# A change to a kernel

A Trainium2 kernel in raw Bass. Each change is traced through the code before it is run; then its result is given, and at the end why.

## The inputs

From the reference program:

~~~python
D_MODEL = 1024
BATCH = 1
SEQ = 1024
DEPTH = 1
D_MIX = 2 * D_MODEL
D_CONV = D_MIX // 2
D_LRU = D_MIX - D_CONV
CONV_GROUPS = 8
LRU_HEADS = 8
LRU_HEAD_DIM = D_LRU // LRU_HEADS
CONV_KERNEL = 31
SHORT_CONV = 4
LRU_C = 8.0
D_IN = 3 * D_CONV + 2 * D_LRU
EPS = 1e-6
GRID_W = 64
CTX_LEN = 256
N_MIXERS = 2
M_HEADS = 4
M_DV = D_MODEL // M_HEADS
M_DK = M_DV // 2
M_CHUNK = 128
M_PROJ = 2 * M_HEADS * M_DK + 2 * M_HEADS * M_DV + 4 * M_HEADS
F_GROUPS = 8
F_GROUP_DIM = D_MODEL // F_GROUPS
FFN_DIM = 2816
CONV_W = 3
_drawn_inputs = setup_inputs
def setup_inputs(seed=0):
    out = dict(first_inputs(seed))
    for name, value in second_inputs(seed + 1).items():
        if name != "x":
            out[name + "_2"] = value
    return out
def setup_inputs(seed=0):
    import zlib
    import numpy as np
    out = dict(_drawn_inputs(seed))
    spreads = {}
    factors = {'dw_b': 3.961,
     'cln_b': 6.651,
     'pw2_b': 3.675,
     'br': 8.0,
     'bi': 5.924,
     'ffn_conv_b_2': 7.823}
    for name, (base, spread) in spreads.items():
        noise = np.random.default_rng([zlib.crc32(name.encode()), seed]).standard_normal(out[name].shape)
        drawn = base * np.exp(spread * noise) if base else spread * noise
        out[name] = __import__('jax').numpy.asarray(drawn.astype(out[name].dtype))
    for name, factor in factors.items():
        out[name] = (out[name] * factor).astype(out[name].dtype)
    return out
~~~

## The kernel

This version passes the check below. Parts that the changes do not touch are left out, as marked.

~~~python
from contextlib import ExitStack
import concourse.bass as bass
from concourse import mybir
F32 = mybir.dt.float32
F32R = mybir.dt.float32r
ALU = mybir.AluOpType
ACT = mybir.ActivationFunctionType
ds = bass.ds
P = 128
EPS = 1e-6
BIG = 1e30
GRID = 64
def block_pair_kernel(nc, A, out):
    x, ctx = A["x"][0], A["ctx_2"][0]
    SEQ, D = x.shape
    CTX = ctx.shape[0]
    KD = D // P
    NT = SEQ // P
# ... lines 19 to 22 left out
    KF = FFN // P
    HEADS, DK, DV = 4, P, D // 4
# ... lines 25 to 31 left out
    VW = DV + 1
# ... lines 33 to 73 left out
    with ExitStack() as ctxs:
# ... lines 75 to 80 left out
        def share(total, *events):
            at_count = 0
            for name, n in events:
                shared[name] = (total, at_count)
                at_count += n
# ... lines 86 to 98 stand in the diff
                sems[name] = sem(name)
            return sems[name]
        BEGIN_AT_ONE = ("ada_used", "ada_summed", "cs_free0", "cs_free1", "res_free0", "res_free1", "msum_ok", "xs_ok",
                        "ri_ps", "lru_out", "lru_y", "vpad_ok", "cs_out", "proj_out0", "proj_out1", "h_out0", "h_out1",
                        "ffn_conv", "ffn_silu", "act_sb",
                        "cs_sb", "ada_sb", "p_ok", "num_free", "yT_free0", "yT_free1", "low_sb0", "low_sb1", "act_out", "bx", "h_sb0", "h_sb1")
        def at(name, n):
            return ev(name), n + (1 if name in BEGIN_AT_ONE else shared.get(name, (name, 0))[1])
        XH = sb("XH", [P, KD, SEQ], F32R)
        XL = sb("XL", [P, KD, SEQ], F32R)
# ... lines 109 to 113 left out
        B1 = sb("B1", [P, KD, SEQ])
        B2 = sb("B2", [P, KD, SEQ])
        VP = SEQ + 32
        LP = SEQ + 4
        SCR = sb("SCR", [P, VP + LP + 5 * SEQ])
# ... lines 119 to 122 left out
        avg = sb("avg", [P, P])
# ... lines 124 to 127 left out
        SC = sb("SC", [P, 9, KD])
# ... lines 129 to 137 left out
        PS = [ctxs.enter_context(nc.psum_tensor(f"PS{b}", [P, SEQ], F32)) for b in range(4)]
        vpad = SCR[:, 0:VP]
        lxpad = SCR[:, VP:VP + LP]
        T = [SCR[:, 0:SEQ], SCR[:, VP:VP + SEQ]] + [SCR[:, VP + LP + SEQ * n:VP + LP + SEQ * (n + 1)] for n in range(5)]
# ... lines 142 to 151 left out
        PIECE = 4 * P
        PIECES = 3 * D // PIECE
        mod_in = [B1[:, 4 * h:4 * h + 4, :].rearrange("p a (b n) -> p (a b) n", n=PIECE) for h in range(2)]
        MOD_PS = PS[2][:, SEQ // 2:SEQ // 2 + 3 * KD]
# ... lines 156 to 187 left out
        NCOL = 3 * 2 * HEADS
        COLS = b1[:, end:end + NCH * NCOL].rearrange("p (c n) -> p c n", n=NCOL)
        ECOL = b2[:, end:end + NCH * 4 * HEADS].rearrange("p (c n) -> p c n", n=4 * HEADS)
        ROWS = b2[0:NCOL, n_loaded + HQ:n_loaded + HQ + ALL]
# ... lines 192 to 197 left out
        taken = [sem("psum_taken0"), sem("psum_taken1")]
# ... lines 199 to 208 left out
        G2, G3 = Product(KD), Product(KD)
# ... lines 210 to 213 left out
        G5 = Product(KD)
        G6 = Product(2 * KF)
        down = [(k, min(KD, KF - k)) for k in range(0, KF, KD)]
        G7 = [Product(KD) for _ in down]
# ... lines 218 to 233 left out
            def link(self, ins):
                self.sig(ins)
                self.wait()
        def bc(a, n):
            return a.rearrange("p (h o) -> p h o", o=1).to_broadcast([a.shape[0], a.shape[1], n])
        def recurrence(eng, prepare, heads, step=None, steps=0):
# ... lines 240 to 262 left out
        def _(sp):
# ... lines 264 to 275 left out
            for q in range(PIECES):
# ... lines 277 to 279 left out
                if q == 1:
                    sp.wait_ge(*at("xT_sb", NT))
                    sp.dma_start(xT_d.rearrange("(k p) t -> p k t", p=P), B2[:]).then_inc(ev("xT_out"), 16)
# ... lines 283 to 292 left out
            def ada_load(j, half):
                sp.wait_ge(*at("ada_summed", 2 * j + half))
                sp.dma_start(b2[:, 0:3 * D].rearrange("p (k n) -> p k n", k=KD),
                             ada_w.rearrange("(k p) n -> p k n", p=P)[:, :, ds(6 * P * j + 3 * P * half, 3 * P)]).then_inc(ev("ada_in"), 16)
# ... lines 297 to 301 left out
            def l1_loads(j, stores):
# ... lines 303 to 306 left out
                else:
                    sp.wait_ge(*at("ctxT_sb", 1))
                    sp.dma_start(ctxT_d.rearrange("(k p) t -> p k t", p=P),
                                 SCR[:, VP:VP + 2 * SEQ].rearrange("p (k t) -> p k t", k=KD)).then_inc(ev("ctxT_out"), 16)
# ... lines 311 to 336 left out
            with sp.Fori(0, KD // 2) as i:
# ... lines 338 to 340 left out
            for s in range(2):
                unit(G3.U + s, s, cols_of(w_out, 0, KD, s * P))
# ... lines 343 to 349 left out
            with sp.Fori(0, KD // 2 - 1) as i:
                for s in range(2):
                    unit(G3.U + 2 + 2 * i + s, s, cols_of(w_out, 0, KD, 2 * P * i + (2 + s) * P))
                    sp.wait_ge(*at(f"res_free{s}", i + 1))
                    sp.dma_start(T[s], xT_d[ds(2 * P * i + (2 + s) * P, P), :]).then_inc(ev(f"res_in{s}"), 16)
            def proj_unit(t, s):
                unit(GxG.U + t, (GxG.U + s) % 2, cols_of(m_in_w, 0, KD, MP - P if isinstance(t, int) and t == 0 else t * P + -P))
            def proj_store(t, s, ctx=False):
                sp.wait_ge(*at("proj_sb", t + 1))
                c0 = 0 if ctx else CTX
# ... lines 360 to 366 stand in the diff
            proj_store(0, 0, True)
            W = ALL // 16
            sp.wait_ge(*at("proj_out0", 16))
# ... lines 370 to 376 stand in the diff
            proj_store(1, 1)
            for t in range(4, 6):
                proj_unit(t, t % 2)
# ... lines 380 to 385 left out
            for t in range(6, Q_TILES + 3):
                proj_unit(t, t % 2)
                proj_store(t - 2, t % 2)
            first = Q_TILES + 1
            with sp.Fori(0, KV_TILES // 2) as i:
                for u in range(2):
                    s = (first + u) % 2
                    proj_unit(2 * i + (first + u + 2), s)
                    proj_store(2 * i + (first + u), s, True)
            first += KV_TILES
            with sp.Fori(0, KD // 2 - 1) as i:
                for u in range(2):
                    s = (first + u) % 2
                    proj_unit(2 * i + (first + u + 2), s)
# ... lines 400 to 490 left out
        def _(pool):
            step = Chain(pool, "pool_step")
            tt = nc.gpsimd.tensor_tensor
            def low(U, slot, kc=KD):
                pool.wait_ge(hi_done, U + 1)
                tt(wl[slot][:, 0:kc, :], raw[slot][:, 0:kc, :], wh[slot][:, 0:kc, :].bitcast(F32), ALU.subtract).then_inc(lo_done, 1)
            pool.sem_inc(lo_done, 2)
            nc.gpsimd.memset(ident[:], 0.0).then_inc(step.sem, 1)
            nc.gpsimd.memset(avg[:], 1.0 / D).then_inc(step.sem, 1)
# ... lines 500 to 515 left out
            nc.gpsimd.memset(msum_t, 0.0).then_inc(ev("msum_zero"), 1)
            nc.gpsimd.memset(vpad[:, 0:TAPS - 1], 0.0).then_inc(ev("pads_zero"), 1)
            nc.gpsimd.memset(lxpad[:, 0:SHORT - 1], 0.0).then_inc(ev("pads_zero"), 1)
            def conv_sum(j):
                pool.wait_ge(*at("conv_ok", j + 1))
                pool.wait_ge(*at("msum_ok", j))
                pool.wait_ge(*at("msum_zero", 1))
                tt(msum_t, msum_t, B1[:, ds(j, 1), :].rearrange("p a t -> p (a t)"), ALU.add).then_inc(ev("msum_ok"), 1)
            def l1_pool(j, summed):
# ... lines 525 to 537 left out
                low(U + 6, 0)
# ... lines 539 to 543 left out
                pool.wait_ge(*at("pads_zero", 2))
                tt(vpad[:, TAPS - 1:TAPS - 1 + SEQ], vc_t, sg_t, ALU.mult).then_inc(ev("vpad_ok"), 1)
            l1_pool(0, False)
            with pool.Fori(1, KD) as j:
                l1_pool(j, True)
            low(G1a.U + 1, (G1a.U + 1) % 2)
# ... lines 550 to 552 left out
            def low_tiles(g, n=None):
                n = n or g.n
                if n >= 2:
                    with pool.Fori(0, n // 2) as i:
                        for s in range(2):
                            low(g.U + 1 + 2 * i + s, (g.U + 1 + s) % 2)
                if n % 2:
                    low(g.U + n, (g.U + n) % 2)
            low(G1a.U + 2, (G1a.U + 2) % 2)
            conv_sum(KD - 1)
            for i in range(2, 4):
                low(G1a.U + 1 + i, (G1a.U + 1 + i) % 2)
            low_tiles(G1b)
            low_tiles(G2)
# ... lines 567 to 579 stand in the diff
                m = M[d]["slots"][slot]
                pool.wait_ge(*at("w_ok", 2 * j + (2 * NC + d + 1)))
                pool.wait_ge(*at("dc_ps", HEADS * 2 * j + HEADS * (2 * NC + d - 1)))
                tt(M[d]["q2"], m["q"], m["U"], ALU.mult).then_inc(ev("q2_ok"), 1)
            with pool.Fori(0, NT // 2) as i:
# ... lines 585 to 590 left out
                tt(o, o, bc(pvec("m_norm_g_2", KD), P), ALU.mult).then_inc(ev("gate_ok"), 1)
            def read_low(c, s):
                pool.wait_ge(*at("xh_r", c + 1))
                tt(XL[:, :, ds(P * c, P)], T[2 + s].rearrange("p (k t) -> p k t", k=KD),
# ... lines 595 to 600 stand in the diff
                for s in range(2):
                    read_low(2 * i + s, s)
                    gate(i + 1, s)
            read_low(NT - 2, 0)
            read_low(NT - 1, 1)
# ... lines 606 to 618 stand in the diff
                if not last:
                    low_tiles(G7[g])
# ... lines 621 to 627 stand in the diff
                        tt(T[0], T[0], T[3], ALU.add).then_inc(ev("zssq_ok"), 1)
        @block.scalar
        def _(act):
            step = Chain(act, "act_step")
# ... lines 632 to 642 left out
            def tiles(g, evac, opened=True, kc=KD, kc_next=KD):
                def pair(i, first, kcs):
                    for s in range(2):
                        if not first:
                            high_at(g.U + 1 + s, i, kcs[s])
                        elif s == 0:
                            high_at(g.U + 2, i, kcs[s])
                        if evac:
                            act.wait_ge(unit_used, 2 * i + (g.U + s + 3))
                            evac(2 * i + s, PS[(g.T + s) % 2], taken[(g.T + s) % 2])
                pair(0, opened, (kc, kc))
                if g.n // 2 > 2:
                    with act.Fori(1, g.n // 2 - 1) as i:
                        pair(i, False, (kc, kc))
                pair(g.n // 2 - 1, False, (kc, kc_next))
            for c in range(NT // 2):
                act.dma_start(B1[:, 2 * c:2 * c + 2, :], x[2 * P * c:2 * P * (c + 1), :].rearrange("(c p) d -> p c d", p=P)).then_inc(ev(f"x_in{c}"), 16)
# ... lines 660 to 682 left out
            def l1_act(j, opened=False):
# ... lines 684 to 695 left out
                f(lxpad[:, SHORT - 1:SHORT - 1 + SEQ], PS[0][:], ACT.Copy).then_inc(ev("lx_sb"), 1)
                act.wait_ge(*at("lx_sb", j + 1))
                act.sem_inc(taken[0], 1)
# ... lines 699 to 707 left out
                act.sem_inc(taken[1], 1)
# ... lines 709 to 716 left out
                f(sg_t, PS[0][:], ACT.Sigmoid).then_inc(taken[0], 1)
# ... lines 718 to 728 left out
                act.sem_inc(taken[1], 1)
# ... lines 730 to 752 left out
            for g, k0 in ((G1a, 0), (G1b, KD // 2)):
                tiles(g, lambda t, ps, tk: f(B2[:, ds(t + k0, 1), :].rearrange("p a t -> p (a t)"), ps[:], ACT.Copy).then_inc(tk, 1), g is G1a)
            second(G2)
            act.wait_ge(*at("var_ps", 1))
# ... lines 757 to 769 left out
            for k in range(KD):
                act.wait_ge(*at("yconv_ok", KD))
                act.wait_ge(unit_used, G2.end)
                f(XH[:, k, :], B1[:, k, :], ACT.Copy).then_inc(ev("xh_G3"), 1)
# ... lines 774 to 788 left out
            for k in range(KD):
                f(XCH[:, k, :], cn[:, k, :], ACT.Identity, scale=SC[:, 4, k:k + 1], bias=ADA[:, k, 1:2]).then_inc(ev("xh_c"), 1)
# ... lines 791 to 795 left out
            act.wait_ge(*at("stat1_ps", 1))
# ... lines 797 to 800 left out
            def proj(t, s, bias, ctx=False, fn=ACT.Identity):
# ... lines 802 to 809 left out
                act.sem_inc(taken[b], 1)
# ... lines 811 to 877 left out
            with act.Fori(0, NT // 2 - 1) as i:
# ... lines 879 to 885 left out
            def y_tiles(i, opened=False):
                if opened:
                    high_at(G5.U + 2, i)
                for s in range(2):
                    if not opened:
                        high_at(G5.U + 1 + s, i)
                    t = 2 * i + s
                    b = (G5.T + s) % 2
                    act.wait_ge(unit_used, 2 * i + (G5.U + s + 3))
                    f(B1[:, ds(t, 1), :].rearrange("p a t -> p (a t)"), PS[b][:], ACT.Copy).then_inc(ev("y_sb"), 1)
# ... lines 896 to 899 left out
                    act.sem_inc(taken[b], 1)
            y_tiles(0, True)
            with act.Fori(1, KD // 2) as i:
                y_tiles(i)
            second(G6)
            act.wait_ge(*at("stat2_ps", 1))
# ... lines 906 to 917 stand in the diff
                act.wait_ge(*at("h2_t", k + 1))
                if k == 0:
                    act.wait_ge(unit_used, G5.end)
                f(XH[:, k, :], T[2 + k % 2], ACT.Identity, bias=ADA[:, 3 * KD + k, 0:1]).then_inc(ev("xh_G6"), 1)
            def ffn_tile(j, opened=False, kc_next=KD):
                high_at(G6.U + 2 if opened else G6.U + 1, j)
# ... lines 924 to 930 left out
                act.sem_inc(taken[b], 1)
                if not opened:
# ... lines 933 to 937 left out
            with act.Fori(1, KF) as j:
                ffn_tile(j)
            n = 0
            for g, (k0, kc) in enumerate(down):
                second(G7[g], kc)
                for k in range(kc):
                    act.wait_ge(*at(f"act_in{n % 2}", 16 * (n // 2 + 1)))
                    if k == 0:
                        act.wait_ge(unit_used, (G6 if g == 0 else G7[g - 1]).end)
# ... lines 947 to 950 left out
                else:
                    for t in range(KD):
# ... lines 953 to 958 left out
                        f(T[3], B1[:, t, :], ACT.Square).then_inc(ev("zsq_ok"), 1)
            act.wait_ge(*at("stat4_ps", 1))
# ... lines 961 to 967 left out
        def _(pe):
            mm = nc.tensor.matmul
            def product(ps, w, kc, X, n, first=0):
# ... lines 971 to 973 left out
                for k in range(kc):
                    for W, Y in ((wh[w], XHt), (wl[w], XHt), (wh[w], XLt)):
                        for c in range(0, n, step_n):
                            last = mm(ps[:, c:c + step_n], W[:, k, :], Y[:, k, c:c + step_n], start=(seen == 0), stop=(seen == total - 1))
                        seen += 1
                return last
            def tile(U, slot, ps, tk, nth, kc=KD, X=(XH, XL), n=SEQ):
                pe.wait_ge(lo_done, U + 3)
                pe.wait_ge(tk, nth + 1)
                product(ps, slot, kc, X, n).then_inc(unit_used, 1)
            def opening(g, ready, kc=KD, before=0):
                pe.wait_ge(lo_done, g.U + 4)
                for s in range(2):
                    pe.wait_ge(taken[(g.T + s) % 2], (g.T + s) // 2 + 1)
                for k in range(kc):
                    pe.wait_ge(*at(ready, before + k + 1))
                    for s in range(2):
                        w, ps = (g.U + s) % 2, PS[(g.T + s) % 2]
                        for n, (W, Y) in enumerate(((wh[w], XH), (wl[w], XH), (wh[w], XL))):
                            for c in range(0, SEQ, 512):
                                last = mm(ps[:, c:c + 512], W[:, k, :], Y[:, k, c:c + 512], start=(k == 0 and n == 0), stop=(k == kc - 1 and n == 2))
                        if k == kc - 1:
                            last.then_inc(unit_used, 1)
# ... lines 997 to 1001 left out
            def stat(ps, src, event):
                for c in range(2):
                    last = mm(ps[:, 512 * c:512 * c + 512], avg[:], src[:, 512 * c:512 * c + 512], start=True, stop=True)
                last.then_inc(ev(event), 1)
            pe.sem_inc(unit_used, 2)
            pe.sem_inc(taken[0], 1)
            pe.sem_inc(taken[1], 1)
            pe.wait_ge(*at("consts", 3))
            for c in range(NT):
# ... lines 1011 to 1014 left out
                for k in range(KD):
                    last = nc.tensor.transpose(PS[c % 2][:, k * P:(k + 1) * P], B1[:, c, k * P:(k + 1) * P], ident[:])
                last.then_inc(ev("xT_ps"), 1)
            pe.wait_ge(*at("stage_in", 16 * len(stage_rows)))
            for t in range(NST):
                last = nc.tensor.transpose(PS[2][:, t * P:(t + 1) * P], SCR[:, t * P:(t + 1) * P], ident[:])
            last.then_inc(ev("stage_ps"), 1)
            pe.wait_ge(*at("diag", 1))
            for c in range(2):
                last = mm(PS[3][:, 512 * c:512 * c + 512], avg[:], T[3][:, 512 * c:512 * c + 512], start=True, stop=True)
            last.then_inc(ev("r_ps"), 1)
            pe.wait_ge(*at("ctxn", 1))
            pe.wait_ge(*at("xT_sb", NT))
            for c in range(NC):
                for k in range(KD):
                    last = nc.tensor.transpose(PS[c][:, k * P:(k + 1) * P], ctx_t[:, c, k * P:(k + 1) * P], ident[:])
            last.then_inc(ev("ctxT_ps"), 1)
            pe.wait_ge(*at("pv", 1))
            for q in range(PIECES):
                pe.wait_ge(*at("mod_sum", q + 1))
                for c in range(4):
                    last = mm(MOD_PS[:, 4 * q + c:4 * q + c + 1], T[4][:, PIECE * (q % 2) + c * P:PIECE * (q % 2) + (c + 1) * P], ones[:], start=True, stop=True)
                last.then_inc(ev("mod_sum_used"), 1)
            def ada(j, half):
                pe.wait_ge(*at("ada_summed", 2 * j + (half + 1)))
                for c in range(3):
                    for v in range(2):
                        last = mm(PS[3][:, 512 * half + 2 * c + v:512 * half + 2 * c + v + 1], ada_acc[:, v, c * P:(c + 1) * P], ones[:], start=True, stop=True)
                last.then_inc(ev("ada_used"), 1)
            def l1_pe(j, opened=False):
# ... lines 1045 to 1052 stand in the diff
                pe.wait_ge(*at("ada_sb", j))
                for c, ps in enumerate((PS[2], PS[3])):
                    for n, (W, Y) in enumerate(((wh[0], xsH), (wl[0], xsH), (wh[0], xsL))):
                        for h in range(0, SEQ, 512):
                            last = mm(ps[:, h:h + 512], W[:, c, :], Y[:, h:h + 512], start=(n == 0), stop=(n == 2))
                last.then_inc(unit_used, 1)
                pe.wait_ge(unit_used, U + 5)
                pe.sem_inc(ev("ri_ps"), 1)
                tile(U + 3, 1, PS[0], taken[0], 2 * j + 1)
                pe.wait_ge(*at("i_ok", j + 1))
                ada(j, 0)
                tile(U + 4, 0, PS[1], taken[1], 2 * j + 1)
                pe.wait_ge(lo_done, U + 5 + 3)
                pe.wait_ge(*at("r_ok", j + 1))
                product(PS[2], 1, KD, (XH, XL), SEQ).then_inc(unit_used, 1)
# ... lines 1068 to 1071 left out
            with pe.Fori(1, KD) as j:
# ... lines 1073 to 1078 left out
            stat(PS[2], msum_t, "mean_ps")
# ... lines 1080 to 1100 left out
            def proj_pairs(first, n, ctx):
                with pe.Fori(0, n // 2) as i:
                    for u in range(2):
                        t = first + u
                        b, w = (GxG.T + t) % 2, (GxG.U + t) % 2
                        if ctx:
                            pe.wait_ge(lo_done, 2 * i + (GxG.U + t + 3))
                            pe.wait_ge(taken[b], i + ((GxG.T + t) // 2 + 1))
# ... lines 1109 to 1113 left out
            DEN = PS[0][:, SEQ - HEADS:SEQ]
            pe.wait_ge(taken[0], (G5.T + 1) // 2 + 1)
            pe.wait_ge(taken[1], G5.T // 2 + 1)
            pe.wait_ge(*at("gate_rows_in", 16))
            for c in range(NCH):
                last = nc.tensor.transpose(PS[1][:, NCOL * c:NCOL * (c + 1)], ROWS[:, P * c:P * (c + 1)], ident[0:NCOL, 0:NCOL])
            last.then_inc(ev("cols_ps"), 1)
            def transposes(k, slot, d, seq):
# ... lines 1122 to 1130 left out
                for h in range(D // P):
                    last = nc.tensor.transpose(PS[1][:, h * P:(h + 1) * P], m["v"][:, h, :], ident[:])
                last.then_inc(ev("t_ps"), 1)
                if seq:
                    if not (isinstance(y, int) and y == 0):
                        pe.wait_ge(*at("p_ok", y))
                    for h in range(HEADS):
                        last = mm(PS[2][:, h * P:(h + 1) * P], m["k"][:, h, :], m["q"][:, h, :], start=True, stop=True)
                    last.then_inc(ev("s_ps"), 1)
            def heads(k, slot, d, seq):
# ... lines 1141 to 1144 left out
                if seq:
# ... lines 1146 to 1148 left out
                    for h in range(HEADS):
                        mm(DEN[:, h:h + 1], m["p"][:, h, :], m["va"][:, h, DV:VW], start=True, stop=False)
                        last = mm(DEN[:, h:h + 1], m["q2"][:, h, :], m["C"][:, h, DV:VW], start=False, stop=True)
                    last.then_inc(ev("den_ps"), 1)
                    pe.wait_ge(*at("num_free", HEADS * y))
                for h in range(HEADS):
                    if seq:
                        num = PS[3][:, DV * h:DV * (h + 1)]
                        mm(num, m["p"][:, h, :], m["va"][:, h, 0:DV], start=True, stop=False)
                        mm(num, m["q2"][:, h, :], m["C"][:, h, 0:DV], start=False, stop=True).then_inc(ev("num_ps"), 1)
                    if h >= 2:
                        pe.wait_ge(*at("c_ok", HEADS * x + (h - 1)))
                    elif not seq:
                        pe.wait_ge(*at("c_ok", HEADS * x))
                    elif h == 1:
                        pe.wait_ge(*at("rec_ok", y + 1))
                    mm(DC[h % 2], m["kw"][:, h, :], m["va"][:, h, :], start=True, stop=True).then_inc(ev("dc_ps"), 1)
# ... lines 1166 to 1168 left out
            with pe.Fori(0, NT // 2) as i:
                for s in range(2):
                    c = 2 * i + s
                    pe.wait_ge(*at("hn_ok", c + 1))
                    pe.wait_ge(*at(f"yT_free{s}", i))
                    for k in range(KD):
                        last = nc.tensor.transpose(PS[s][:, k * P:(k + 1) * P],
                                                   HN[s][:, k * P:(k + 1) * P], ident[:])
                    last.then_inc(ev("hT_ps"), 1)
            half = SEQ // 2
            pe.wait_ge(lo_done, G5.U + 4)
            for c in range(2):
# ... lines 1181 to 1187 stand in the diff
                            last = mm(ps[:, half * c:half * (c + 1)], W[:, k, :], Y[:, k, half * c:half * (c + 1)],
                                      start=(k == 0 and n == 0), stop=(k == KD - 1 and n == 2))
                    if c == 1:
                        last.then_inc(unit_used, 1)
# ... lines 1192 to 1199 stand in the diff
                opening(G7[g], "xl_G7", kc, k0)
# ... lines 1201 to 1208 stand in the diff
                    last = nc.tensor.transpose(PS[t % 2][:, k * P:(k + 1) * P], B1[:, k, t * P:(t + 1) * P], ident[:])
                last.then_inc(ev("out_ps"), 1)
        @block.vector
        def _(dve):
            step = Chain(dve, "dve_step")
            V = nc.vector
            def log1p(e, s, z, p):
                step.link(V.tensor_scalar(s, e, 2.0, None, ALU.add))
                step.link(V.reciprocal(s, s))
# ... lines 1218 to 1226 left out
            for c in range(NT):
                dve.wait_ge(*at("xT_ps", c + 1))
                V.tensor_copy(B2[:, :, c * P:(c + 1) * P], PS[c % 2][:].rearrange("p (k t) -> p k t", k=KD)).then_inc(ev("xT_sb"), 1)
            dve.wait_ge(*at("stage_ps", 1))
# ... lines 1231 to 1233 left out
            step.link(V.reciprocal(small[:, 2, 0:NT + NC], small[:, 1, 0:NT + NC]))
# ... lines 1235 to 1252 left out
            dve.wait_ge(*at("ctxT_ps", 1))
# ... lines 1254 to 1283 left out
            dve.wait_ge(*at("r_ps", 1))
# ... lines 1285 to 1288 left out
            for k in range(KD):
                if k >= 2:
                    dve.wait_ge(*at("xl_L1", k - 1))
                V.scalar_tensor_tensor(out=T[5 + k % 2], in0=B2[:, k, :], scalar=SC[:, 0, k:k + 1], in1=PS[3][:], op0=ALU.mult, op1=ALU.mult).then_inc(ev("h_t"), 1)
# ... lines 1293 to 1295 left out
            def short_conv(j):
                step.link(V.tensor_copy(PJd[:, TAPS:NJ], PJ[:, ds(j, 1), TAPS:NJ].rearrange("p a n -> p (a n)")))
                dve.wait_ge(*at("lx_sb", j + 1))
                dve.wait_ge(*at("pads_zero", 2))
                dve.wait_ge(*at("bx", j))
                step.link(V.tensor_scalar(xs_t, lxpad[:, 0:SEQ], PJd[:, TAPS + 1:TAPS + 2], PJd[:, TAPS + SHORT + 1:TAPS + SHORT + 2],
                                          ALU.mult, ALU.add))
                for t in range(1, SHORT):
                    ins = V.scalar_tensor_tensor(out=xs_t, in0=lxpad[:, t:t + SEQ], scalar=PJd[:, TAPS + 1 + t:TAPS + 2 + t],
                                                 in1=xs_t, op0=ALU.mult, op1=ALU.add)
                    if t < SHORT - 1:
                        step.link(ins)
                ins.then_inc(ev("xs_ok"), 1)
# ... lines 1309 to 1324 left out
            def ada_sum(j, half, both):
                dve.wait_ge(*at("ada_in", 32 * j + 16 * (half + 1)))
                dve.wait_ge(*at("ada_used", 2 * j + half))
# ... lines 1328 to 1335 left out
            def ada_copy(j):
                dve.wait_ge(*at("ada_used", 2 * j + 2))
                for half in range(2):
                    ins = V.tensor_copy(ADA[:, ds(6 * j + 3 * half, 3), :], PS[3][:, 512 * half:512 * half + 6].rearrange("p (c t) -> p c t", t=2))
                ins.then_inc(ev("ada_sb"), 1)
            short_conv(0)
            ada_sum(0, 0, True)
            lru(0)
            for first, end, both in ((1, CTX_STEPS + 1, True), (CTX_STEPS + 1, KD, False)):
                n = 1 + (SHORT - 1) + 1 + (TAPS - 1) + 1 + 2 * (KD * (2 if both else 1) - 1)
                with dve.Fori(first, end) as j:
# ... lines 1347 to 1354 stand in the diff
                step.base += first * n
                step.done(end - first)
            ada_sum(KD - 1, 1, False)
# ... lines 1358 to 1362 left out
            stt = V.scalar_tensor_tensor
            step.link(stt(out=SC[:, 4, :], in0=ADA[:, KD:2 * KD, 1], scalar=1.0, in1=pvec("pre_mix_g_2", KD), op0=ALU.add, op1=ALU.mult))
            step.link(stt(out=SC[:, 5, :], in0=ADA[:, KD:2 * KD, 0], scalar=1.0, in1=pvec("pre_mix_g_2", KD), op0=ALU.add, op1=ALU.mult))
            step.link(V.tensor_tensor(SC[:, 5, :], SC[:, 5, :], pvec("final_g", KD), ALU.mult))
            step.link(V.tensor_tensor(SC[:, 6, :], ADA[:, 2 * KD:3 * KD, 0], pvec("post_mix_g_2", KD), ALU.mult))
            step.link(stt(out=SC[:, 7, :], in0=ADA[:, 4 * KD:5 * KD, 0], scalar=1.0, in1=pvec("pre_ffn_g_2", KD), op0=ALU.add, op1=ALU.mult))
            step.link(V.tensor_tensor(SC[:, 8, :], ADA[:, 5 * KD:6 * KD, 0], pvec("post_ffn_g_2", KD), ALU.mult))
            dve.sem_inc(ev("sc_ok"), 1)
            conv(KD - 1)
            dve.wait_ge(*at("mean_ps", 1))
            dve.wait_ge(*at("msum_ok", KD))
            for k in range(KD):
                step.link(V.tensor_tensor(B1[:, k, :], B1[:, k, :], PS[2][:], ALU.subtract))
                if k == 0:
                    step.link(V.tensor_tensor(T[5], B1[:, 0, :], B1[:, 0, :], ALU.mult))
                else:
                    step.link(V.tensor_tensor(T[4], B1[:, k, :], B1[:, k, :], ALU.mult))
# ... lines 1380 to 1386 left out
            for k in range(KD):
                V.tensor_tensor(B1[:, k, :], B1[:, k, :], T[6], ALU.mult).then_inc(ev("ln_t"), 1)
# ... lines 1389 to 1418 left out
            for k in range(KD):
                dve.wait_ge(*at("xh_G3", k + 1))
                V.tensor_tensor(XL[:, k, :], B1[:, k, :], XH[:, k, :].bitcast(F32), ALU.subtract).then_inc(ev("xl_G3"), 1)
            def g3(t, s, i, ps, tk):
# ... lines 1423 to 1426 left out
                stt(out=row, in0=T[2], scalar=SC[:, 1, :][:, ds(t, 1)], in1=T[s], op0=ALU.mult, op1=ALU.add).then_inc(ev("x1_ok"), 1)
# ... lines 1428 to 1438 left out
            dve.wait_ge(*at("stat1_ps", 1))
            step.link(V.tensor_scalar(T[1], PS[2][:], EPS, EPS, ALU.add, ALU.mult))
            dve.wait_ge(*at("stat1_ps2", 1))
# ... lines 1442 to 1445 left out
            def x_low(k):
                dve.wait_ge(*at("xh_Gx", k + 1))
                stt(out=XL[:, k, :], in0=T[4 + k % 2], scalar=ADA[:, k, 0:1], in1=XH[:, k, :].bitcast(F32), op0=ALU.add, op1=ALU.subtract).then_inc(ev("xl_Gx"), 1)
            for k in range(KD):
                if k >= 2:
                    dve.wait_ge(*at("xl_Gx", k - 1))
                stt(out=T[4 + k % 2], in0=B2[:, k, :], scalar=SC[:, 5, k:k + 1], in1=T[1], op0=ALU.mult, op1=ALU.mult).then_inc(ev("x2n"), 1)
# ... lines 1453 to 1458 left out
            for k in range(KD):
                stt(out=B2[:, k, :], in0=B2[:, k, :], scalar=pcol("final_g", k), in1=T[0], op0=ALU.mult, op1=ALU.mult).then_inc(ev("x2_sb"), 1)
# ... lines 1461 to 1463 left out
            stt(out=LS[:, 0, :], in0=LS[:, 0, :], scalar=0.0, in1=LS[:, 4, :], op0=ALU.min, op1=ALU.subtract).then_inc(ev("lf_sb"), 1)
# ... lines 1465 to 1501 left out
            DEN = PS[0][:, SEQ - HEADS:SEQ]
            def col(cols, q, n, d):
                return cols[:, ds(chunk_of(n, d), 1), (2 * q + d) * HEADS:(2 * q + d + 1) * HEADS].rearrange("p a h -> p (a h)")
            def weigh(k, slot, d, seq):
                m, w = M[d]["slots"][slot], M[d]
                n, x, j, y = indices(k, slot, d)
                if seq:
                    dve.wait_ge(*at(f"chunk_in{d}{slot}", 32 * k + 32))
                    step.link(V.tensor_tensor(m["M"], m["M"], bc(col(COLS, 0, n, d), P), ALU.subtract))
                    stt(out=m["M"], in0=m["M"], scalar=0.0, in1=mask[d][:].rearrange("p (o t) -> p o t", o=1).to_broadcast([P, HEADS, P]), op0=ALU.max, op1=ALU.add).then_inc(ev("d_ok"), 1)
# ... lines 1512 to 1517 left out
            def heads(k, slot, d, seq):
                n, x, j, y = indices(k, slot, d)
                if seq:
# ... lines 1521 to 1525 left out
                    V.reciprocal(r, r).then_inc(ev("rec_ok"), 1)
                last = P - 1 if d == 0 else 0
                dve.wait_ge(*at("w_ok", x + 1))
                for h in range(HEADS):
                    dve.wait_ge(*at("dc_ps", HEADS * x + (h + 1)))
                    C = M[d]["C"][:, h, :]
# ... lines 1532 to 1536 left out
            def read_sum(c, s, i):
                dve.wait_ge(*at(f"h_in{s}", 32 * i + 32))
                row = B1[:, ds(c, 1), :]
                V.tensor_tensor(row, row, B2[:, ds(c, 1), :], ALU.add).then_inc(ev("hs_ok"), 1)
            def read_norm(c, s, i):
                dve.wait_ge(*at("hrms", c + 1))
                step.link(V.reciprocal(small[:, 5, 0:HEADS], small[:, 4, 0:HEADS]))
# ... lines 1544 to 1546 left out
                V.tensor_tensor(HN[s].rearrange("p (h e) -> p h e", h=HEADS), B1[:, ds(c, 1), :].rearrange("p a (h e) -> p (a h) e", h=HEADS),
                                bc(small[:, 5, 0:HEADS], DV), ALU.mult).then_inc(ev("hn_ok"), 1)
            def read_gate(c, s, i):
# ... lines 1550 to 1552 left out
                V.tensor_tensor(T[2 + s], PS[s][:], T[s], ALU.mult).then_inc(ev("yT_ok"), 1)
                dve.wait_ge(*at("yT_ok", c + 1))
                dve.sem_inc(ev(f"yT_free{s}"), 1)
# ... lines 1556 to 1559 left out
            with dve.Fori(0, NT // 2 - 1) as i:
# ... lines 1561 to 1563 left out
                    read_sum(2 * i + s + 2, s, i + 1)
                    read_norm(2 * i + s + 2, s, i + 1)
            step.done(NT // 2 - 1)
            read_gate(NT - 2, 0, NT // 2 - 1)
# ... lines 1568 to 1582 stand in the diff
            def h2_low(k):
                dve.wait_ge(*at("xh_G6", k + 1))
                stt(out=XL[:, k, :], in0=T[2 + k % 2], scalar=ADA[:, 3 * KD + k, 0:1], in1=XH[:, k, :].bitcast(F32),
                    op0=ALU.add, op1=ALU.subtract).then_inc(ev("xl_G6"), 1)
            for k in range(KD):
                if k >= 2:
                    dve.wait_ge(*at("xl_G6", k - 1))
                stt(out=T[2 + k % 2], in0=B2[:, k, :], scalar=SC[:, 7, k:k + 1], in1=T[6], op0=ALU.mult, op1=ALU.mult).then_inc(ev("h2_t"), 1)
# ... lines 1591 to 1597 left out
            with dve.Fori(0, KF) as j:
                step.loop(j, 1)
                dve.wait_ge(*at("g_sb", 2 * j + 2))
                step.link(stt(out=grid(T[1])[:, :, 1:GRID], in0=grid(T[0])[:, :, 0:GRID - 1], scalar=pcol("ffn_conv_w", j),
                              in1=grid(T[1])[:, :, 1:GRID], op0=ALU.mult, op1=ALU.add))
                stt(out=grid(T[1])[:, :, 0:GRID - 1], in0=grid(T[0])[:, :, 1:GRID], scalar=pcol("ffn_conv_w", j + 2 * KF),
# ... lines 1604 to 1610 left out
                dve.sem_inc(taken[b], 1)
            step.done(KF)
            n = 0
            for g, (k0, kc) in enumerate(down):
# ... lines 1615 to 1618 left out
                def down_evac(t, s, i, ps, tk, g=g):
                    row = B1[:, ds(t, 1), :].rearrange("p a t -> p (a t)")
                    ins = V.tensor_copy(row, ps[:]) if g == 0 else V.tensor_tensor(row, ps[:], row, ALU.add)
                    ins.then_inc(ev("z_ok"), 1)
                    dve.wait_ge(*at("z_ok", t + (g * KD + 1)))
# ... lines 1624 to 1633 stand in the diff
        "m_in_w_2", "m_in_b_2", "m_norm_g_2", "m_out_w_2"]
def kernel(**inputs):
    import numpy as _np
    import concourse.bacc as _bacc
# ... lines 1638 to 1650 left out
~~~

## The check

Each version is built for the chip and then run in the instruction-level simulator with its race detector on. The run must end, and the outputs must be finite and agree with the reference within bounds. A version can fail by a data race, a semaphore race, a deadlock, NaN or inf, wrong values, a read of memory that it has not written, or a refusal by the build. The simulator fills memory that was never written with NaN and refuses most reads of bytes that still belong to an earlier tile.

## Change 1, to the kernel above

~~~diff
--- before.py
+++ after.py
@@ -86,13 +86,13 @@
         share("x_high", ("xh_L1", KD), ("xh_G1", KD), ("xh_G2", KD), ("xh_G3", KD), ("xh_c", KD), ("xh_Gx", KD), ("xh_r", NT), ("xh_G6", KD), ("xh_G7", KF))
         share("x_low", ("xl_L1", KD), ("xl_G1", KD), ("xl_G2", KD), ("xl_G3", KD), ("xl_c", KD), ("xl_Gx", KD), ("xl_r", NT), ("xl_G6", KD), ("xl_G7", KF))
         share("dve_stage", *((n, 1) for n in ("stage_zero", "pv", "diag", "ctxn", "pj", "mod_ok", "sc_ok", "var_ok", "n1_ms", "lf_sb", "rows_sb", "rec_zero", "n2_done")))
-        share("pe_stage", *((n, 1) for n in ("stage_ps", "r_ps", "ctxT_ps", "mean_ps", "var_ps", "stat1_ps", "stat1_ps2", "stat2_ps", "stat3_ps", "stat4_ps")))
+        share("pe_stage", *((n, 1) for n in ("stage_ps", "r_ps", "ctxT_ps", "mean_ps", "var_ps", "stat1_ps", "stat1_ps2", "stat2_ps", "stat4_ps")))
         share("act_stage", *((n, 1) for n in ("rms", "lam_e", "ln_sd", "n1_sd2", "n1_sd1", "f_e", "n2_sd", "n3_sd", "n4_sd")))
         for a, b, n in (("xsh", "w_ok", KD), ("xsl", "va_ok", KD), ("i_ok", "kw_ok", KD), ("r_ok", "t_ps", KD), ("th_ok", "e_ok", KD),
                         ("m2", "q2_ok", KD), ("mult_ok", "d_ok", KD), ("lx_sb", "s_ps", KD), ("ls_sb", "den_ps", KD), ("a_ok", "num_ps", KD),
                         ("xT_ps", "gate_ok", NT), ("xT_sb", "hs_ok", NT)):
             share(f"{a}_then_{b}", (a, n), (b, 0))
-        share("pool_stage", ("msum_zero", 1), ("pads_zero", 2), ("xssq_zero", 1))
+        share("pool_stage", ("msum_zero", 1), ("pads_zero", 2))
         def ev(name):
             name = shared.get(name, (name, 0))[0]
             if name not in sems:
@@ -360,7 +360,7 @@
                 dst, src = (proj_d[GATE_ROW:MP, c0:ALL], stage[s][P - 4 * HEADS:P, c0:ALL]) if isinstance(t, int) and t == 0 else \
                     (proj_d[ds(t * P + -P, P), c0:ALL], stage[s][:, c0:ALL])
                 sp.dma_start(dst, src).then_inc(ev(f"proj_out{s}"), 16)
-            for t in range(3):
+            for t in range(4):
                 proj_unit(t, t % 2)
             sp.wait_ge(*at("x2_sb", KD))
             sp.dma_start(x2_d.rearrange("(k p) t -> p k t", p=P), B2[:]).then_inc(ev("x2_out"), 16)
@@ -370,7 +370,6 @@
             for d in range(2):
                 r = GATE_ROW + (2 * d + 1) * HEADS
                 sp.dma_start(LS[64 * d:64 * d + 64, 0, :], proj_d[r:r + HEADS, :].rearrange("h (a w) -> (h a) w", w=W)).then_inc(ev("f_in"), 16)
-            proj_unit(3, 1)
             sp.wait_ge(*at("x2_out", 16))
             sp.dma_start(RI[0:HEADS, :], proj_d[GATE_ROW:GATE_ROW + HEADS, :]).then_inc(ev("rows_in"), 16)
             sp.dma_start(UN[0][32:32 + HEADS, :], proj_d[GATE_ROW + 2 * HEADS:GATE_ROW + 3 * HEADS, :]).then_inc(ev("rows_in"), 16)
@@ -567,13 +566,19 @@
             pool.wait_ge(*at("xl_G2", KD))
             nc.gpsimd.memset(T[4], 0.0).then_inc(ev("ssq_ok"), 1)
             nc.gpsimd.memset(T[6], 0.0).then_inc(ev("ssq_ok"), 1)
-            with pool.Fori(0, KD // 2) as i:
+            def x1_sums(i, opened=False):
                 for s in range(2):
-                    low(G3.U + 1 + 2 * i + s, (G3.U + 1 + s) % 2)
+                    if not opened:
+                        low(G3.U + 1 + 2 * i + s, (G3.U + 1 + s) % 2)
                     pool.wait_ge(*at("sq_ok", 2 * i + s + 1))
                     pool.wait_ge(*at("ssq_ok", 2 * (2 * i + s) + 2))
                     tt(T[4], T[4], T[3], ALU.add).then_inc(ev("ssq_ok"), 1)
                     tt(T[6], T[6], T[5], ALU.add).then_inc(ev("ssq_ok"), 1)
+            for u in range(1, 3):
+                low(G3.U + u, (G3.U + u) % 2)
+            x1_sums(0, True)
+            with pool.Fori(1, KD // 2) as i:
+                x1_sums(i)
             low_tiles(GxG)
             low_tiles(Gx)
             def q2(j, d, slot):
@@ -595,6 +600,7 @@
                    XH[:, :, ds(P * c, P)].bitcast(F32), ALU.subtract).then_inc(ev("xl_r"), 1)
                 pool.wait_ge(*at("xl_r", c + 1))
                 pool.sem_inc(ev(f"low_sb{s}"), 1)
+            low(G5.U + 1, (G5.U + 1) % 2)
             gate(0, 0)
             gate(0, 1)
             with pool.Fori(0, NT // 2 - 1) as i:
@@ -606,13 +612,17 @@
             pool.wait_ge(*at("yT_ok", NT))
             pool.wait_ge(*at("xl_r", NT))
             nc.gpsimd.memset(T[4], 0.0).then_inc(ev("yssq_ok"), 1)
-            nc.gpsimd.memset(T[5], 0.0).then_inc(ev("xssq_zero"), 1)
-            with pool.Fori(0, KD // 2) as i:
+            def y_sums(i, opened=False):
                 for s in range(2):
-                    low(G5.U + 1 + 2 * i + s, (G5.U + 1 + s) % 2)
+                    if not opened:
+                        low(G5.U + 1 + 2 * i + s, (G5.U + 1 + s) % 2)
                     pool.wait_ge(*at("ysq_ok", 2 * i + s + 1))
                     pool.wait_ge(*at("yssq_ok", 2 * i + s + 1))
                     tt(T[4], T[4], T[3], ALU.add).then_inc(ev("yssq_ok"), 1)
+            low(G5.U + 2, G5.U % 2)
+            y_sums(0, True)
+            with pool.Fori(1, KD // 2) as i:
+                y_sums(i)
             low_tiles(G6)
             for g in range(len(down)):
                 last = g == len(down) - 1
@@ -621,7 +631,10 @@
                 else:
                     nc.gpsimd.memset(T[0], 0.0).then_inc(ev("zssq_ok"), 1)
                     for t in range(KD):
-                        if t < KD - 1:
+                        if t == 0:
+                            for u in range(1, 3):
+                                low(G7[g].U + u, (G7[g].U + u) % 2, down[g][1])
+                        elif 2 <= t < KD - 1:
                             low(G7[g].U + 1 + t, (G7[g].U + 1 + t) % 2, down[g][1])
                         pool.wait_ge(*at("zsq_ok", t + 1))
                         pool.wait_ge(*at("zssq_ok", t + 1))
@@ -906,12 +919,10 @@
             f(T[6], PS[2][:], ACT.Sqrt, bias=eps[:]).then_inc(ev("n2_sd"), 1)
             for k in range(KD):
                 act.wait_ge(*at("x3_sb", k + 1))
-                if k == 0:
-                    act.wait_ge(*at("stat2_ps", 1))
                 if k >= 2:
-                    act.wait_ge(*at("xssq_ok", k - 1))
+                    act.wait_ge(*at("xsq_used", k - 1))
                 f(T[2 + k % 2], B2[:, k, :], ACT.Square).then_inc(ev("xsq_ok"), 1)
-            act.wait_ge(*at("stat3_ps", 1))
+            act.wait_ge(*at("xsq_used", KD))
             act.wait_ge(*at("n2_done", 1))
             f(T[6], PS[3][:], ACT.Sqrt, bias=eps[:]).then_inc(ev("n3_sd"), 1)
             for k in range(KD):
@@ -1045,8 +1056,8 @@
                 U = 6 * j
                 if not opened:
                     tile(U, 0, PS[0], taken[0], 2 * j)
+                    tile(U + 1, 1, PS[1], taken[1], 2 * j)
                     ada(j + -1, 1)
-                    tile(U + 1, 1, PS[1], taken[1], 2 * j)
                 pe.wait_ge(lo_done, U + 2 + 3)
                 pe.wait_ge(*at("xsl", j + 1))
                 pe.wait_ge(*at("cs_sb", j))
@@ -1181,7 +1192,7 @@
                 pe.wait_ge(*at("xl_r", (c + 1) * NT // 2))
                 for s in range(2):
                     if c == 0:
-                        pe.wait_ge(*at(f"yT_free{s}", NT // 2))
+                        pe.wait_ge(*at(f"yT_free{(G5.T + s) % 2}", NT // 2))
                     w, ps = (G5.U + s) % 2, PS[(G5.T + s) % 2]
                     for k in range(KD):
                         for n, (W, Y) in enumerate(((wh[w], XH), (wl[w], XH), (wh[w], XL))):
@@ -1192,8 +1203,11 @@
             tiles(G5)
             pe.wait_ge(*at("yssq_ok", KD + 1))
             stat(PS[2], T[4], "stat2_ps")
-            pe.wait_ge(*at("xssq_ok", KD))
-            stat(PS[3], T[5], "stat3_ps")
+            for k in range(KD):
+                pe.wait_ge(*at("xsq_ok", k + 1))
+                for c in range(2):
+                    last = mm(PS[3][:, 512 * c:512 * c + 512], avg[:], T[2 + k % 2][:, 512 * c:512 * c + 512], start=(k == 0), stop=(k == KD - 1))
+                last.then_inc(ev("xsq_used"), 1)
             opening(G6, "xl_G6")
             tiles(G6)
             for g, (k0, kc) in enumerate(down):
@@ -1201,8 +1215,8 @@
                 tiles(G7[g], kc=kc)
             pe.wait_ge(*at("zssq_ok", KD + 1))
             stat(PS[2], T[0], "stat4_ps")
-            pe.wait_ge(*at("fin_ok", KD))
             for t in range(NT):
+                pe.wait_ge(*at("fin_ok", KD * (1 + t // (NT // 2))))
                 if t >= 2:
                     pe.wait_ge(*at("fin_sb", t - 1))
                 for k in range(KD):
@@ -1347,8 +1361,8 @@
                     step.loop(j, n)
                     step.base -= first * n
                     ada_sum(j + -1, 1, both)
+                    short_conv(j)
                     ada_copy(j + -1)
-                    short_conv(j)
                     ada_sum(j, 0, both)
                     conv(j + -1)
                     lru(j)
@@ -1568,15 +1582,11 @@
             read_gate(NT - 1, 1, NT // 2 - 1)
             dve.wait_ge(*at("n2_sd", 1))
             step.link(V.reciprocal(T[6], T[6]))
-            dve.wait_ge(*at("xssq_zero", 1))
             for k in range(KD):
                 dve.wait_ge(*at("y_sb", KD))
                 step.link(V.tensor_tensor(B1[:, k, :], B1[:, k, :], T[6], ALU.mult))
                 dve.wait_ge(*at(f"x2_in{k % 2}", 16 * (k // 2 + 1)))
                 stt(out=B2[:, k, :], in0=B1[:, k, :], scalar=SC[:, 6, k:k + 1], in1=T[k % 2], op0=ALU.mult, op1=ALU.add).then_inc(ev("x3_sb"), 1)
-                dve.wait_ge(*at("xsq_ok", k + 1))
-                V.tensor_tensor(T[5], T[5], T[2 + k % 2], ALU.add).then_inc(ev("xssq_ok"), 1)
-                dve.wait_ge(*at("xssq_ok", k + 1))
             dve.sem_inc(ev("n2_done"), 1)
             dve.wait_ge(*at("n3_sd", 1))
             step.link(V.reciprocal(T[6], T[6]))
@@ -1624,10 +1634,12 @@
                     dve.sem_inc(tk, 1)
                 tiles(G7[g], down_evac)
             dve.wait_ge(*at("n4_sd", 1))
-            step.link(V.reciprocal(T[6], T[6]))
-            for k in range(KD):
-                step.link(V.tensor_tensor(B1[:, k, :], B1[:, k, :], T[6], ALU.mult))
-                stt(out=B1[:, k, :], in0=B1[:, k, :], scalar=SC[:, 8, k:k + 1], in1=B2[:, k, :], op0=ALU.mult, op1=ALU.add).then_inc(ev("fin_ok"), 1)
+            for c in range(2):
+                half = slice(c * SEQ // 2, (c + 1) * SEQ // 2)
+                step.link(V.reciprocal(T[6][:, half], T[6][:, half]))
+                for k in range(KD):
+                    step.link(V.tensor_tensor(B1[:, k, half], B1[:, k, half], T[6][:, half], ALU.mult))
+                    stt(out=B1[:, k, half], in0=B1[:, k, half], scalar=SC[:, 8, k:k + 1], in1=B2[:, k, half], op0=ALU.mult, op1=ALU.add).then_inc(ev("fin_ok"), 1)
 _INS = ["x", "c", "norm_g", "mod_w", "mod_b", "w_in", "dw_w", "dw_b", "cln_g", "cln_b", "pw2_w", "pw2_b", "sc_w", "sc_b",
         "wr", "br", "wi", "bi", "lam", "w_out", "final_g", "c_2", "ctx_2", "c_ctx_2", "ada_w_2", "ada_b_2", "pre_mix_g_2",
         "post_mix_g_2", "pre_ffn_g_2", "post_ffn_g_2", "ffn_up_w_2", "ffn_conv_w_2", "ffn_conv_b_2", "ffn_down_w_2",
~~~

### Trace

1. The hunks:
 - `stat3_ps` leaves `pe_stage`, and `xssq_zero` leaves `pool_stage`.
 - SP issues `proj_unit(3, 1)` before the x2 store.
 - Pool's G3, G5 and last G7 loops move some `low` calls forward (wl/raw slots). `low(G5.U + 1)` moves before `gate(0, 0)`.
 - ACT waits `xsq_used`. PE accumulates the squares in T[2], T[3] into PS[3], replacing the DVE sum in T[5].
 - PE runs tile U+1 before `ada(j-1, 1)`. DVE runs `short_conv(j)` before `ada_copy(j-1)`.
 - The G5 opening waits on `yT_free{(G5.T+s)%2}`.
 - The final normalisation is split into two column halves, and `fin_ok` now reaches 16.

2. Shared counts. `at` adds the offset computed by `share`. With `stat3_ps` gone, `stat4_ps` has offset 8 and its wait is for 9. PE increments stage_ps, r_ps, ctxT_ps, mean_ps, var_ps, stat1_ps, stat1_ps2, stat2_ps, stat4_ps: nine. The pool members still sum in order: msum_zero 1, pads_zero 2. The counts agree.

3. SP: unit 3 before x2_out. Its raw slot was last held by unit GxG.U+1, released by `low(GxG.U + 1)`, the first call of `low_tiles(GxG)`. That needs the high part of GxG.U+1, whose wh slot was held by GxG.U-1, the last G3 tile. Does anything there need x2_out? G3 finishes before x2_sb is produced, and the x2 store only reads B2. No printed line closes a cycle.

4. Layer 1 reorder, first trip j=1 (U=6). PE: tile(6), tile(7) into PS[1] with taken[1] ≥ 3, then ada(0,1) with ada_summed at 2. DVE: ada_sum(0,1), short_conv(1), then ada_copy(0) waiting ada_used for 2. short_conv(1) needs lx_sb 2, from tile(6) alone. Tile(7) needs lo_done 10, that is `low(7)`. Could Pool hold low(7) behind conv_sum(0), which needs conv(0), behind ada_copy(0)? Lines 525 to 537 are left out; the visible `low(U + 6, 0)` shows that the body runs lows through the unit, and nothing printed places the sum first. Middle j=4 and last j=7 repeat the offsets.

5. PSUM in the same place. ada(j-1,1) writes PS[3] columns 512 to 517. Gate matmuls into PS[3] come after `pe.wait_ge(*at("ada_sb", j))`, and ada_copy reads only after ada_used 2j. The previous reader of PS[3] is before i_ok or r_ok j, already waited on by PE. `ada_acc` is rewritten by ada_sum(j,0) only after ada_used 2j. `short_conv` reads lxpad and writes xs_t, neither touched by ada_copy. The loop's link count n is unchanged because both calls remain.

6. Pool G3 and G5. Pool now wants low(U+1) and low(U+2) before sum 0. For G5, `y_tiles(0, True)` starts with `high_at(G5.U + 2, i)`, ahead of any evacuation, and the opening increments unit_used without the sums. So low(U+2) arrives. In trip i=1, low(U+3) and low(U+4) match `high_at(G5.U + 1 + s, i)`; i=3 ends at U+8. `(G5.U)%2` is the slot of U+2. For G3 the ACT lines 774 to 788 are left out; the same opened form would serve.

7. `low(G5.U + 1)` before the gates. It waits hi_done for G5.U+2. Does ACT make that high part before it needs a gate? Lines 811 to 877 are left out, so the position of that high part is not visible. The wl slot was last read by G5.U-1, and the high of U+1 waits on that unit.

8. Last G7 group: t=0 issues U+1, U+2; t=1 none; t=2 to 6 issue U+3 to U+7. Previously U+1 to U+7: same set and order. Of `zssq_ok`, square 0 needs only the memset count, so ACT can reach the high of U+2 unless it first waits for sum 0; ACT's lines 953 to 958 are left out.

9. Squares. ACT square k writes T[2+k%2]; for k=2 it waits xsq_used 1, for k=7 it waits 6: the matmuls that read k-2 are done. PE waits xsq_ok k+1. Start at k=0 and stop at k=7 in each of PS[3]'s two banks; the Trainium skill's PSUM page says the first matmul clears the whole bank's bits, and each 512-column output is its own bank. avg holds 1/D, so the accumulated result is the mean over all D. Operands are fp32 SBUF tiles, legal for PE.

10. Removed waits. Was `stat2_ps` on ACT needed for T[3]? ACT already fills T[6] from PS[2] before this loop, so it follows stat2. ACT's Sqrt reads PS[3] after xsq_used 8, the last matmul. It overwrites T[6] after n2_done; DVE's last T[6] reads are each closed by `step.link`. DVE writes T[2], T[3] again for h2 only after n3_sd, hence after PE's reads. The same n3_sd follows x3_sb 8, so B2 is complete for DVE. T[5] has no reader left in this stretch. The x2 reload of T[0], T[1] by SP is in left-out lines; x3_sb is still produced by DVE.

11. G5 opening. Transposes use PS[s], freed by `yT_free{s}`. The new index names the bank really written, PS[(G5.T+s)%2]; the wait value is 4+1, reached after four increments. If G5.T is odd this is stricter in the right place.

12. Final halves. c=0 covers columns 0 to 511, fin_ok 1 to 8; t=0 to 3 read columns 0 to 511 after 8. c=1 gives 9 to 16; t=4 to 7 wait 16. In-place writes on the second half are disjoint from PE's reads. PE writes PS[0], PS[1], and DVE touches no PSUM here. New overlap: ACT's output copies (961 to 967) run while DVE reads B2 and T[6] columns 512 and up. The staging buffer is not printed; a race would need it to be B1, B2, or T[6]. No printed line shows that.

13. Weighing. No printed fault was found. The riskiest new access is PE's read of the T[2], T[3] squares, closed by xsq_ok and `act.wait_ge(*at("xsq_used", k - 1))`. The remaining doubt lies in the early lows (a deadlock) and the output staging (a race). The forecast is a pass.

Verdict before the run: it passes the check (chance of passing: 77 in 100).

### Result

The version passed the check.

## Why change 1 passed

A near version failed with a data race:

~~~text
PsumBankConflict: PSUM bank conflict (core 0): DVE READ(PS1) and the earlier PE WRITE(PS1) both use PSUM bank 2, partitions 0-31, and nothing orders them: the earlier instruction is PE instruction #5613 and engine DVE is only synchronized with PE instructions through #5610.
Prior Instruction I-5752 :  PE Matmult out=[dt.float32@PS1_set:[[1024, 128], [1, 512]]] in=[dt.float32r@XL_set:[[8192, 128], [1, 512]], dt.float32r@wh1_set:[[1024, 128], [1, 128]]] start_tensor_calc=False stop_tensor_calc=False tile_size=(128, 128) tile_position=(0, 0) 
[cut]
~~~

From that version to this one:

~~~diff
--- before.py
+++ after.py
@@ -87,5 +87,5 @@
         share("x_low", ("xl_L1", KD), ("xl_G1", KD), ("xl_G2", KD), ("xl_G3", KD), ("xl_c", KD), ("xl_Gx", KD), ("xl_r", NT), ("xl_G6", KD), ("xl_G7", KF))
         share("dve_stage", *((n, 1) for n in ("stage_zero", "pv", "diag", "ctxn", "pj", "mod_ok", "sc_ok", "var_ok", "n1_ms", "lf_sb", "rows_sb", "rec_zero", "n2_done")))
-        share("pe_stage", *((n, 1) for n in ("stage_ps", "r_ps", "ctxT_ps", "mean_ps", "var_ps", "stat1_ps", "stat1_ps2", "stat2_ps", "stat3_ps", "stat4_ps")))
+        share("pe_stage", *((n, 1) for n in ("stage_ps", "r_ps", "ctxT_ps", "mean_ps", "var_ps", "stat1_ps", "stat1_ps2", "stat2_ps", "stat4_ps")))
         share("act_stage", *((n, 1) for n in ("rms", "lam_e", "ln_sd", "n1_sd2", "n1_sd1", "f_e", "n2_sd", "n3_sd", "n4_sd")))
         for a, b, n in (("xsh", "w_ok", KD), ("xsl", "va_ok", KD), ("i_ok", "kw_ok", KD), ("r_ok", "t_ps", KD), ("th_ok", "e_ok", KD),
@@ -1193,5 +1193,5 @@
                 for s in range(2):
                     if c == 0:
-                        pe.wait_ge(*at(f"yT_free{s}", NT // 2))
+                        pe.wait_ge(*at(f"yT_free{(G5.T + s) % 2}", NT // 2))
                     w, ps = (G5.U + s) % 2, PS[(G5.T + s) % 2]
                     for k in range(KD):
~~~

The place most easily broken is the opening of G5 on PE. Its matmuls go to `PS[(G5.T + s) % 2]`, the banks from which DVE has just read the transposed `HN[s]` in `V.tensor_tensor(T[2 + s], PS[s][:], T[s], ALU.mult)`. DVE frees each bank with `dve.sem_inc(ev(f"yT_free{s}"), 1)`, and PE must be ordered after DVE's read of the bank it writes next.

The near version waited on `yT_free{s}` while writing `PS[(G5.T + s) % 2]`. The message shows a PE matmul of `wh1` with XL into PS1 and a DVE read of PS1, with nothing ordering them. That fits an odd `G5.T` (its value is not printed): trip s=0 then writes PS[1] after waiting only for `yT_free0`, which says nothing about the read of PS[1] by `read_gate(NT - 1, 1, NT // 2 - 1)`. The message does not name the DVE instruction; that read is the likely one.

The kernel before the change has the same `yT_free{s}` wait and passes. There the opening's wait for `lo_done` at `G5.U + 4` needs `low(G5.U + 1)`, which Pool issues only after `pool.wait_ge(*at("yT_ok", NT))`, so it comes after DVE's last read. The change moves that `low` ahead of the gates, and the `yT_free` wait then has to protect the bank.

In this version `yT_free{(G5.T + s) % 2}` names the written bank. The count is 1 + 4 = 5: one initial, four from the loop trips and final call of that parity.

The rule comes from the message, and the Trainium skill's PSUM page agrees: two engines on one bank and quadrant must be ordered, by bank. The other differing line cannot make this race, but it is not inert: with `stat3_ps` still in `share`, `stat4_ps` has offset 9 and its wait is for 10, while PE increments `pe_stage` only nine times, so by the printed code the near version would also have deadlocked there.

On a chip. No chip run of this version is shown, and a pass in the simulator leaves that open.

The trace in hindsight. The forecast was right. Step 11 decided it: the new index "names the bank really written", and five is the right count. It left the parity of `G5.T` open; the near run points to odd. Step 7 missed that moving `low(G5.U + 1)` ahead of the gates also removes the order from `yT_ok` to the opening, which is what makes the old index fail.

Step 12 is false in "DVE touches no PSUM here" only if `down_evac` counts, and that comes before `n4_sd`, so it stands. Step 13 ranks the squares as riskiest; the near run places the sharper risk in step 11. 

Steps 4, 6, 7, 8 and 12 rested partly on left-out lines. The pass settles, for the simulator, the early `low` calls, `conv_sum` against tile U+1, and the output staging.

To carry over. When a product's opening writes `PS[(G.T + s) % 2]`, check that the wait before it names the free event of that same bank, not of the loop index s, or that another wait covers the last read of that bank.
